# A change to a kernel

A Trainium2 kernel in Tile for eight cores. Each change is traced through the code before it is run; then its result is given, and at the end why.

## The inputs

From the reference program:

~~~python
D_MODEL = 1024
BATCH = 1
SEQ = 2048
DEPTH = 1
HEAD_DIM = 64
D_DIFF = D_MODEL // 2
D_DIL = D_MODEL - D_DIFF
DIFF_V_DIM = 2 * HEAD_DIM
N_HEADS_DIFF = D_DIFF // DIFF_V_DIM
N_HEADS_DIL = D_DIL // HEAD_DIM
D_MIX = D_DIFF + D_DIL
D_IN = 3 * D_DIFF + 3 * D_DIL
DIL_PATTERNS = ((128, 1), (512, 4), (2048, 16))
DIL_BLOCK = 64
Q_BLOCK = 128
D_FF = 4 * D_MODEL
D_PLE = 256
ROPE_THETA = 10000.0
NORM_EPS = 1e-6
SUBLN_EPS = 1e-5
NEG_INF = -1e30
kernel_name = "hybrid_diffattn_dilated_encoder_layer"
_drawn_inputs = setup_float32
def setup_float32(seed: int = 0) -> dict:
    key = jax.random.key(0)
    ks = jax.random.split(key, 20)
    f32 = jnp.float32
    nrm = lambda k, shape, s: jax.random.normal(k, shape, f32) * s
    gain = lambda k, shape: 1.0 + 0.05 * jax.random.normal(k, shape, f32)
    return {
        "x": jax.random.normal(ks[0], (BATCH, SEQ, D_MODEL), f32),
        "p": jax.random.normal(ks[1], (DEPTH, BATCH, SEQ, D_PLE), f32),
        "w_in": nrm(ks[2], (DEPTH, D_MODEL, D_IN), D_MODEL ** -0.5),
        "w_out": nrm(ks[3], (DEPTH, D_MIX, D_MODEL), D_MIX ** -0.5),
        "g_mix": gain(ks[4], (DEPTH, D_MODEL)),
        "lambda_q1": nrm(ks[5], (DEPTH, HEAD_DIM), 0.1),
        "lambda_k1": nrm(ks[6], (DEPTH, HEAD_DIM), 0.1),
        "lambda_q2": nrm(ks[7], (DEPTH, HEAD_DIM), 0.1),
        "lambda_k2": nrm(ks[8], (DEPTH, HEAD_DIM), 0.1),
        "g_subln": gain(ks[9], (DEPTH, DIFF_V_DIM)),
        "g_mlp": gain(ks[10], (DEPTH, D_MODEL)),
        "w_up": nrm(ks[11], (DEPTH, D_MODEL, D_FF), D_MODEL ** -0.5),
        "w_down": nrm(ks[12], (DEPTH, D_FF, D_MODEL), 0.5 * D_FF ** -0.5),
        "g_ple": gain(ks[13], (DEPTH, D_MODEL)),
        "w_ple_gate": nrm(ks[14], (DEPTH, D_MODEL, D_MODEL), D_MODEL ** -0.5),
        "w_ple_proj": nrm(ks[15], (DEPTH, D_PLE, D_MODEL), D_PLE ** -0.5),
        "g_final": gain(ks[16], (D_MODEL,)),
    }
def setup_float32(seed=0):
    import zlib
    import numpy as np
    out = dict(_drawn_inputs(seed))
    spreads = {}
    factors = {'lambda_q1': 8.0, 'lambda_k2': 3.149, 'g_ple': 7.338}
    for name, (base, spread) in spreads.items():
        noise = np.random.default_rng([zlib.crc32(name.encode()), seed]).standard_normal(out[name].shape)
        drawn = base * np.exp(spread * noise) if base else spread * noise
        out[name] = __import__('jax').numpy.asarray(drawn.astype(out[name].dtype))
    for name, factor in factors.items():
        out[name] = (out[name] * factor).astype(out[name].dtype)
    return out
def setup_inputs():
    return {k: jnp.asarray(v).astype(jnp.bfloat16) for k, v in setup_float32(0).items()}
~~~

## The kernel

This version passes the check below. Parts that the changes do not touch are left out, as marked.

~~~python
import math
import numpy as np
import ml_dtypes
import concourse.bass as bass
import concourse.tile as tile
from concourse import mybir
from concourse.replica_groups import get_cc_xor_peer_info
BF = mybir.dt.bfloat16
F = mybir.dt.float32
ACT = mybir.ActivationFunctionType
ALU = mybir.AluOpType
AX = mybir.AxisListType
RG = [list(range(8))]
S = 2048
D = 1024
def input_shard_spec():
    return {
        "x": (None, ("core_a", "core_b", "hbm"), None),
        "p": (None, None, ("core_a", "core_b", "hbm"), None),
    }
def _tables():
    bf = ml_dtypes.bfloat16
# ... lines 23 to 26 left out
    sinT = np.concatenate([-sin, sin, -sin, sin], axis=0)
    big = np.float32(3.3e38)
    pp = np.arange(128)[:, None]
    c = np.arange(256)[None, :]
    m = np.where((c >= pp) & (c <= pp + 128), big, 0.0)
    ma = np.concatenate([m[:, 128:256], m[:, 0:128], m, m, m], axis=1)
    m16 = np.where(np.abs(pp - np.arange(128)[None, :]) <= 64, big, 0.0)
    misc = np.concatenate([np.eye(128), m16, ma], axis=1)
    dl = np.abs(np.arange(3968)[None, :] - 1920 - pp)
    hit = (dl <= 64) | ((dl <= 256) & (dl % 4 == 0)) | ((dl <= 1024) & (dl % 16 == 0))
    win = np.where(hit, big, -big)
    return (
        np.concatenate([cosT, sinT], axis=0).astype(np.float32).astype(bf),
        np.concatenate([np.zeros(256), np.ones(2048), np.zeros(256), np.ones(4096), np.zeros(2048)])[None, :].repeat(2, axis=0).astype(np.float32).astype(bf),
        misc.astype(np.float32).astype(bf),
        win.astype(np.float32).astype(bf),
    )
def kernel(tc, ins, outs):
# ... lines 45 to 48 left out
    trig = nc.inline_tensor(trig_np, name="trig")
    misc_d = nc.inline_tensor(misc_np, name="misc_tab")
    pid = nc.gpsimd.partition_id()
    pid_sp = nc.sync.partition_id()
    KB = 1024
    from contextlib import ExitStack
    with ExitStack() as st:
# ... lines 56 to 58 left out
        sm = st.enter_context(tc.sbuf_pool(name="sm", bufs=4))
        pb = st.enter_context(tc.psum_pool(name="pb", bufs=4))
        po = st.enter_context(tc.psum_pool(name="po", bufs=4))
        dr = st.enter_context(tc.tile_pool(name="dr", bufs=1, space=bass.MemoryType.DRAM))
        def after(inst, prev):
            tc.add_manual_dep(
                inst.ins, prev.ins.name,
                mybir.DependencyInfo(mybir.DependencyClass.NoSync, mybir.DependencyReason.DATA), reason="order")
        loads = []
        def wload(out, in_):
            i = nc.sync.dma_start(out=out, in_=in_)
            loads.append(i)
            if len(loads) > 2:
                tc.add_manual_dep(
                    i.ins, loads[-3].ins.name,
                    mybir.DependencyInfo(mybir.DependencyClass.Sync, mybir.DependencyReason.DATA),
                    reason="bounded prefetch",
                )
            return i
        xin = sb.tile([128, 2, D], BF, name="xin")
        for c in range(2):
            nc.sync.dma_start(out=xin[:, c, :], in_=ins["x"][0, 128 * c:128 * c + 128, :])
        misc = sb.tile([128, 1280], BF, name="misc")
        ident, m16, ma = misc[:, 0:128], misc[:, 128:256], misc[:, 256:1280]
        growa = ov.tile([8, 128], BF, name="growa", offset=121 * KB)
        grow = ov.tile([32, 128], BF, name="grow", offset=122 * KB)
        nc.vector.memset(grow[:], 0.0)
        nc.scalar.dma_start(out=growa[:], in_=ins["g_mix"][0, :].rearrange("(k p) -> k p", p=128))
        nc.scalar.dma_start(out=misc[:, 0:128], in_=misc_d[:, 0:128])
        cs = ov.tile([128, 2, 256], BF, name="cs", offset=123 * KB)
        nc.gpsimd.dma_start(out=cs[:], in_=trig[:, bass.ds(pid * 256, 256)].rearrange("(a p) t -> p a t", a=2))
        win = {}
        order = [("kd", 512), ("qd", 0), ("kg", 2048), ("qg", 1536), ("vg", 2560), ("vd", 1024)]
        for i, (n, c0) in enumerate(order):
            t = ov.tile([128, 8, 512], BF, name=f"win_{n}", offset=8 * KB * i)
            win[n] = t
            for a_, b_ in ((0, 256), (256, 512)) if i == 0 else ((0, 512),):
                wload(t[:, :, a_:b_], ins["w_in"][0, :, c0 + a_:c0 + b_].rearrange("(k p) n -> p k n", p=128))
        nc.sync.dma_start(out=grow[0:8, :], in_=ins["g_mlp"][0, :].rearrange("(k p) -> k p", p=128))
        nc.sync.dma_start(out=grow[8:16, :], in_=ins["g_ple"][0, :].rearrange("(k p) -> k p", p=128))
        nc.sync.dma_start(out=grow[16:17, :], in_=ins["g_subln"][0:1, :])
        nc.sync.dma_start(out=misc[:, 128:1280], in_=misc_d[:, 128:1280])
        lamv = ov.tile([128, 4, 64], BF, name="lamv", offset=117 * KB)
        for i, n in enumerate(["lambda_q1", "lambda_q2", "lambda_k1", "lambda_k2"]):
            nc.sync.dma_start(out=lamv[:, i, :], in_=ins[n][0, :].partition_broadcast(128))
        gfin = sb.tile([128, D], BF, name="gfin")
        nc.sync.dma_start(out=gfin[:], in_=ins["g_final"][:].partition_broadcast(128))
        prow = ov.tile([128, 2, 256], BF, name="prow", offset=116 * KB)
        nc.sync.dma_start(out=prow[:], in_=ins["p"][0, 0].rearrange("(c p) e -> p c e", c=2))
        RX, RO, R4 = 128 * KB, 136 * KB, 64 * KB
        o = RO
        def at(shape, name, dt=BF, **kw):
            nonlocal o
            t = ov.tile(shape, dt, name=name, offset=o, **kw)
            n = 2 if dt == BF else 4
            for d in shape[1:]:
                n *= d
            o += (n + 31) // 32 * 32 * kw.get("bufs", 1)
            return t
        sK = at([64, 8, 2, 256], "sK")
        sQ = at([64, 8, 2, 2, 64], "sQ")
# ... lines 120 to 141 left out
        zt = ov.tile([128, 2, 64], BF, name="zt", offset=120 * KB)
        nc.vector.memset(zt[:], 0.0)
        vpad = dr.tile([2560, 64], BF, name="vpad")
        nc.sync.dma_start(out=Kd[64:66, :], in_=rows[:, 0:2560])
        nc.sync.dma_start(out=rK[64:66].rearrange("p s m r -> p (s m r)"), in_=rows[:, 2560:6656])
        nc.sync.dma_start(out=rQ[64:66].rearrange("p s m c i -> p (s m c i)"), in_=rows[:, 6656:8704])
        nc.sync.dma_start(out=Qd[64:66, :], in_=rows[:, 6656:8704])
        nc.sync.dma_start(out=vpad[0:256, :].rearrange("(t p) d -> p t d", p=128), in_=zt[:])
        nc.sync.dma_start(out=vpad[2304:2560, :].rearrange("(t p) d -> p t d", p=128), in_=zt[:])
        w_ple = ov.tile([128, 2, D], BF, name="w_ple_s", offset=RX + 4 * KB)
        wload(w_ple[:], ins["w_ple_proj"][0].rearrange("(k p) n -> p k n", p=128))
        nc.vector.memset(sV[:, :, :, 128:130], 1.0)
        def late_consts(after):
            def ms(ap, v):
                i = nc.gpsimd.memset(ap, v)
                tc.add_manual_dep(
                    i.ins, after.ins.name,
                    mybir.DependencyInfo(mybir.DependencyClass.Sync, mybir.DependencyReason.DATA), reason="norm first")
            ms(Kd[0:64, 0:256], 0.0)
# ... lines 161 to 168 left out
        gcol = sb.tile([128, 32], F, name="gcol")
        gsub = sb.tile([128, 1], F, name="gsub")
        neglam = sb.tile([128, 1], F, name="neglam")
        def gains(src, lo, n):
            gps = po.tile([128, 32], BF, name="one")
            nc.tensor.transpose(gps[:, 0:n], src[0:n, :], ident[0:n, 0:n])
            nc.vector.tensor_copy(gcol[:, lo:lo + n], gps[:, 0:n])
        def late_gains():
            gains(grow, 8, 24)
            nc.vector.tensor_scalar(gsub[:], gcol[:, 24:25], 1.0 - (0.8 - 0.6), None, op0=ALU.mult)
            lamp = ov.tile([128, 2, 64], F, name="lamp", offset=118 * KB)
            nc.vector.tensor_tensor(lamp[:], lamv[:, 0:2, :], lamv[:, 2:4, :], op=ALU.mult)
            lams = sb.tile([128, 2], F, name="lams")
            nc.vector.tensor_reduce(lams[:], lamp[:], axis=AX.X, op=ALU.add)
            lame = sb.tile([128, 2], F, name="lame")
            nc.scalar.activation(lame[:], lams[:], ACT.Exp)
            lam_init = 0.8 - 0.6 * math.exp(0.0)
            nc.vector.scalar_tensor_tensor(neglam[:], lame[:, 1:2], -lam_init, lame[:, 0:1], op0=ALU.add, op1=ALU.subtract)
        warm = ov.tile([128, 512], BF, name="warm", offset=114 * KB + 512)
        nc.vector.memset(warm[:], 0.0)
        wps = po.tile([128, 512], F, name="one")
        for _ in range(6):
            nc.tensor.matmul(wps[:], warm[:, 0:128], warm[:], start=True, stop=True)
        gains(growa, 0, 8)
        mhalf = sb.tile([128, 4], F, name="mhalf")
        nc.vector.memset(mhalf[:], -0.5)
        def rsqrt(out, in_, eps, n):
            t = sm.tile([128, n], F, name=f"rs_in{n}")
            nc.gpsimd.tensor_scalar(t[:], in_, eps, None, op0=ALU.add)
            return nc.gpsimd.tensor_tensor(out, t[:], mhalf[:, 0:n], op=ALU.pow)
        xT = ov.tile([128, 8, 256], BF, name="xT", offset=RX)
        rx = sb.tile([128, 2], F, name="rx")
        ssx = sm.tile([128, 2], F, name="ssx")
        for c in range(2):
            junk = ov.tile([128, D], BF, name="junk_in", offset=124 * KB)
            sq_i = nc.scalar.activation(junk[:], xin[:, c, :], ACT.Square, scale=1.0 / math.sqrt(D), accum_out=ssx[:, c:c + 1])
        for n in range(2):
            for c in range(2):
                tp = po.tile([128, 4, 128], BF, name="one")
                for k in range(4):
                    nc.tensor.transpose(tp[:, k, :], xin[:, c, 128 * (4 * n + k):128 * (4 * n + k) + 128], ident)
                if n and c:
                    for k in range(4):
                        after(nc.scalar.activation(xT[:, 4 + k, 128:256], tp[:, k, :], ACT.Copy, scale=gcol[:, 4 + k:5 + k]), sq_i)
                    continue
                nc.vector.tensor_tensor(
                    xT[:, 4 * n:4 * n + 4, 128 * c:128 * c + 128], tp[:],
                    gcol[:, 4 * n:4 * n + 4].unsqueeze(2).broadcast_to([128, 4, 128]), op=ALU.mult)
        rx_i = rsqrt(rx[:], ssx[:], 1e-6, 2)
        rhi = sm.tile([128, 2], BF, name="rhi")
        nc.vector.tensor_copy(rhi[:], rx[:])
        rlo = sm.tile([128, 2], BF, name="rlo")
        nc.vector.tensor_tensor(rlo[:], rx[:], rhi[:], op=ALU.subtract)
        rbc = po.tile([128, 2, 128], F, name="one")
        for c in range(2):
            nc.tensor.matmul(rbc[:, c, :], rhi[:, c:c + 1].broadcast_to([128, 128]), ident, start=True, stop=False)
            rbc_mm = nc.tensor.matmul(rbc[:, c, :], rlo[:, c:c + 1].broadcast_to([128, 128]), ident, start=False, stop=True)
        cs2 = sb.tile([128, 2, 256], BF, name="cs2")
        for a in range(2):
            cs2_i = nc.vector.tensor_tensor(cs2[:, a, :], cs[:, a, :], rbc[:].rearrange("p c t -> p (c t)"), op=ALU.mult)
        ropen = [0]
        raws = []
        ones2 = sb.tile([128, 2], BF, name="ones2")
        nc.vector.memset(ones2[:], 0.0)
        nc.vector.memset(ones2[0:64, 0:1], 1.0)
        nc.vector.memset(ones2[64:128, 1:2], 1.0)
        sqs = []
        kd_mm = [None]
        def rope_block(wt):
            i = ropen[0] % 2
            ropen[0] += 1
            raw = ov.tile([128, 4, 256], BF, name=f"raw{ropen[0]}", offset=(48 + 8 * i) * KB)
            sw = ov.tile([128, 4, 256], BF, name=f"sw{ropen[0]}", offset=(50 + 8 * i) * KB)
            m1 = ov.tile([128, 4, 256], BF, name=f"m1{ropen[0]}", offset=(52 + 8 * i) * KB)
            m2 = ov.tile([128, 4, 256], BF, name=f"m2{ropen[0]}", offset=(54 + 8 * i) * KB)
            for hh in range(2):
                e = slice(2 * hh, 2 * hh + 2)
                ps = pb.tile([128, 2, 256], F, name="big")
                for b in range(2):
                    for k in range(8):
                        mm = nc.tensor.matmul(ps[:, b, :], wt[:, k, 128 * (2 * hh + b):128 * (2 * hh + b) + 128], xT[:, k, :], start=(k == 0), stop=(k == 7))
                        if len(raws) < 2 and (hh or b):
                            after(mm, rbc_mm)
                        elif len(raws) == 2:
                            after(mm, kd_mm[0])
                        kd_mm[0] = mm if len(raws) < 2 else kd_mm[0]
                raws.append(nc.scalar.copy(raw[:, e, :], ps[:]))
                sq = ov.tile([128, 2, 256], BF, name="sq", offset=126 * KB, bufs=2)
                nc.scalar.activation(sq[:], raw[:, e, :], ACT.Square)
                sqs.append(sq)
                for g in range(4):
                    i_ = nc.vector.tensor_copy(sw[32 * g:32 * g + 32, e, :], raw[32 * (g ^ 1):32 * (g ^ 1) + 32, e, :])
                    if len(raws) <= 2:
                        after(i_, cs2_i)
                nc.vector.tensor_tensor(m1[:, e, :], raw[:, e, :], cs2[:, 0, :].unsqueeze(1).broadcast_to([128, 2, 256]), op=ALU.mult)
                norm_cols(sq, len(sqs) - 1)
                nc.vector.tensor_tensor(m2[:, e, :], sw[:, e, :], cs2[:, 1, :].unsqueeze(1).broadcast_to([128, 2, 256]), op=ALU.mult)
            return m1, m2
        def a2a(dst, src, pattern):
            with tc.collective(replica_groups=RG, shared_outs=[dst], sems=1) as cc:
                (recv,) = cc.sems
                inc = cc.remote_dma_broadcast_einops(dst, src, remote_sem=recv, rearrange=pattern)
                cc.wait_inc(recv, inc, acquire=[dst])
        PAT = "R p S f -> S p R f"
# ... lines 273 to 279 left out
        def norm_cols(sq, i):
            for b in range(2):
                for c in range(2):
                    nc.tensor.matmul(nps[0][:, c, 2 * (2 * i + b):2 * (2 * i + b) + 2], sq[:, b, 128 * c:128 * c + 128], ones2[:],
                                     start=True, stop=True)
        def norm_flags():
            nm = sm.tile([128, 2], F, name="nm")
            nc.vector.tensor_reduce(nm[:], nps[0][:], axis=AX.X, op=ALU.max)
            nc.vector.tensor_tensor(nm[:], nm[:], rx[:], op=ALU.mult)
            nmb = sm.tile([128, 2], F, name="nmb")
            nc.vector.tensor_tensor(nmb[:], nm[:], rx[:], op=ALU.mult)
            nc.vector.tensor_copy(sVd[:, :, :, 64], nmb[:].unsqueeze(1).broadcast_to([128, 8, 2]))
            nc.vector.tensor_copy(sVd[:, :, :, 65], nmb[:].unsqueeze(1).broadcast_to([128, 8, 2]))
        def v_block(wt, evac):
            for c in range(2):
                ps = po.tile([128, 512], F, name="one")
                for k in range(8):
                    nc.tensor.matmul(ps[:], xT[:, k, 128 * c:128 * c + 128], wt[:, k, :], start=(k == 0), stop=(k == 7))
                evac(c, ps)
        with tc.collective(replica_groups=RG, shared_outs=[dK, dQ, dKg, dQg, dV, dVg], sems=6) as cc:
            incs = {}
            def send(i, dst, src):
                incs[i] = cc.remote_dma_broadcast_einops(dst, src, remote_sem=cc.sems[i], rearrange=PAT)
            def wait(i, dst):
                cc.wait_inc(cc.sems[i], incs[i], acquire=[dst])
            nps[0] = po.tile([128, 2, 32], F, name="one")
            m1, m2 = rope_block(win["kd"])
            sK5 = sK[:].rearrange("p (h u) m r -> p h u m r", u=2)
            for m in range(2):
                q = slice(64 * m, 64 * m + 64)
                nc.vector.tensor_tensor(sK5[:, :, 0, m, :], m1[q], m2[q], op=ALU.add)
            nc.vector.tensor_copy(sK5[:, :, 1, :, :], sK5[:, :, 0, :, :])
            send(0, dK, sK[:].rearrange("p s m r -> p s (m r)"))
            late_consts(rx_i)
            m1, m2 = rope_block(win["qd"])
            for m in range(2):
                q = slice(64 * m, 64 * m + 64)
                for c in range(2):
                    v1 = m1[q, :, 128 * c:128 * c + 128].rearrange("p h (u i) -> p h u i", u=2)
                    v2 = m2[q, :, 128 * c:128 * c + 128].rearrange("p h (u i) -> p h u i", u=2)
                    ov_ = sQ[:, :, m, c, :].rearrange("p (h u) i -> p h u i", u=2)
                    nc.vector.tensor_tensor(ov_, v1, v2, op=ALU.add)
            send(1, dQ, sQ[:].rearrange("p s m c i -> p s (m c i)"))
            for i, n, dst, rdst in ((2, "kg", sDk, dKg), (3, "qg", sDq, dQg)):
                m1, m2 = rope_block(win[n])
                d4 = dst[:].rearrange("p (b u) r -> p b u r", u=2)
                for u in range(2):
                    q = slice(64 * u, 64 * u + 64)
                    nc.vector.tensor_tensor(d4[:, :, u, :], m1[q], m2[q], op=ALU.add)
                send(i, rdst, dst[:])
            norm_flags()
            wait(0, dK)
            wait(1, dQ)
            v_block(win["vg"], lambda c, ps: nc.scalar.activation(
                sVd[:, :, c, 0:64], ps[:].rearrange("p (h d) -> p h d", h=8), ACT.Copy, scale=rx[:, c:c + 1]))
            send(5, dVg, sVd[:].rearrange("p s c d -> p s (c d)"))
            late_gains()
            pT = sb.tile([128, 2, 256], BF, name="pT")
            tp = po.tile([128, 2, 256], BF, name="one")
            for c in range(2):
                for k in range(2):
                    nc.tensor.transpose(tp[:, k, 128 * c:128 * c + 128], prow[:, c, 128 * k:128 * k + 128], ident)
            nc.vector.tensor_copy(pT[:], tp[:])
            def vd_evac(c, ps):
                o_ = sV[:, :, c, 0:128].rearrange("p (h u) d -> p h u d", u=2)
                i_ = ps[:].rearrange("p (h d) -> p h d", h=4).unsqueeze(2).broadcast_to([128, 4, 2, 128])
                nc.scalar.activation(o_, i_, ACT.Copy, scale=rx[:, c:c + 1])
            v_block(win["vd"], vd_evac)
            send(4, dV, sV[:].rearrange("p s c d -> p s (c d)"))
            wait(2, dKg)
# ... lines 350 to 357 left out
        def ple_proj(c, n):
            if n == 0:
                ple[c] = sb.tile([128, D], BF, name=f"ple{c}")
            ps = po.tile([128, 512], F, name="one")
            for k in range(2):
                mm = nc.tensor.matmul(ps[:], pT[:, k, 128 * c:128 * c + 128], w_ple[:, k, 512 * n:512 * n + 512], start=(k == 0), stop=(k == 1))
            nc.vector.tensor_copy(ple[c][:, 512 * n:512 * n + 512], ps[:])
            return mm
        ple = [None, None]
        LIM = 480.0
        fm = sm.tile([128, 1], BF, name="fm")
        nc.vector.tensor_reduce(fm[:], rVd[:, :, 64], axis=AX.X, op=ALU.max)
        fT = po.tile([1, 128], BF, name="one")
        fT_mm = nc.tensor.transpose(fT[:], fm[:], ident)
        f1 = sm.tile([1, 1], F, name="f1")
        nc.vector.tensor_reduce(f1[:], fT[:], axis=AX.X, op=ALU.max)
        fi = sm.tile([1, 1], mybir.dt.int32, name="fi")
        nc.vector.tensor_scalar(fi[:], f1[:], LIM, None, op0=ALU.is_gt)
        after(ple_proj(0, 0), fT_mm)
        ple_proj(0, 1)
        ET = mybir.EngineType
        unsafe = nc.values_load(fi[0:1, 0:1], engines=[ET.PE, ET.DVE, ET.Activation, ET.SP], min_val=0, max_val=1)
        with tc.If(unsafe > 0):
            wtab = ov.tile([128, 3968], BF, name="wtab", offset=0)
            nc.sync.dma_start(out=wtab[:], in_=win_d[:, :])
            tmp = ov.tile([128, 4, 512], F, name="wtmp", offset=8 * KB)
            qc = ov.tile([64, 128], BF, name="qc", offset=o_pt + 10 * KB)
            m1_ = ov.tile([128, 32], F, name="m1_", offset=o_pt + 10 * KB + 768)
            for i in range(16):
                m, c, qt = i // 8, i // 4 % 2, i % 4
                nc.scalar.copy(qc[:].rearrange("p (s i) -> p s i", s=2), rQ[0:64, 2 * qt:2 * qt + 2, m, c, :])
                for g in range(4):
                    ps = pb.tile([128, 512], F, name="big")
                    nc.tensor.matmul(ps[:].rearrange("p (a r) -> p a r", a=2), qc[:], rK[0:64, 2 * g:2 * g + 2, m, :], start=True, stop=True)
                    nc.scalar.copy(tmp[:, g, :], ps[:])
                nc.vector.tensor_reduce(m1_[:, i:i + 1], tmp[:].rearrange("p a b -> p (a b)"), axis=AX.X, op=ALU.max)
            for qt in range(16):
                for g in range(4):
                    ps = pb.tile([128, 512], F, name="big")
                    nc.tensor.matmul(ps[:], Qd[0:64, 128 * qt:128 * qt + 128], Kd[0:64, 256 + 512 * g:768 + 512 * g], start=True, stop=True)
                    w0 = 1920 - 128 * qt + 512 * g
                    nc.vector.tensor_tensor(tmp[:, g, :], ps[:], wtab[:, w0:w0 + 512], op=ALU.min)
                nc.vector.tensor_reduce(m1_[:, 16 + qt:17 + qt], tmp[:].rearrange("p a b -> p (a b)"), axis=AX.X, op=ALU.max)
            mhl = ov.tile([128, 2, 32], BF, name="mhl", offset=o_pt + 10 * KB + 896)
            nc.vector.tensor_scalar(mhl[:, 0, :], m1_[:], -1.0, None, op0=ALU.mult)
            nc.vector.scalar_tensor_tensor(mhl[:, 1, :], m1_[:], -1.0, mhl[:, 0, :], op0=ALU.mult, op1=ALU.subtract)
            z = ov.tile([128, 66], BF, name="z", offset=o_pt + 11 * KB)
            nc.vector.memset(z[:], 0.0)
            for i in range(32):
                nc.vector.tensor_copy(z[:, 64:66], mhl[:, :, i])
                row = po.tile([66, 128], F, name="one")
                nc.tensor.matmul(row[:], z[:], ident, start=True, stop=True)
                if i < 16:
                    m, c, qt = i // 8, i // 4 % 2, i % 4
                    nc.scalar.copy(rQ[64:66, 2 * qt:2 * qt + 2, m, c, :], row[64:66, :].rearrange("p (s i) -> p s i", s=2))
                else:
                    nc.scalar.copy(Qd[64:66, 128 * (i - 16):128 * (i - 16) + 128], row[64:66, :])
        w_out = ov.tile([128, 8, D], BF, name="w_out_s", offset=RO)
        for hh in range(2):
            i_ = wload(w_out[:, 4 * hh:4 * hh + 4, :], ins["w_out"][0, 512 * hh:512 * hh + 512, :].rearrange("(k p) n -> p k n", p=128))
            if hh == 0:
                tc.add_manual_dep(
                    i_.ins, vst.ins.name,
                    mybir.DependencyInfo(mybir.DependencyClass.Sync, mybir.DependencyReason.DATA), reason="exchange first")
        w_up = []
        for i in range(8):
            t = ov.tile([128, 8, 512], BF, name=f"w_up{i}", offset=8 * KB * i)
            w_up.append(t)
            wload(t[:], ins["w_up"][0, :, 512 * i:512 * i + 512].rearrange("(k p) n -> p k n", p=128))
        rO = []
        last_so = [None]
        pending = []
        mix_in = []
        def diff_attn(c, hook=None, fill=None):
            accs = [po.tile([128, 3, 129], F, name="one") for _ in range(3)]
            first = [None] * 3
            def acc(i):
                return accs[i // 3][:, i % 3, :]
            seq = [None]
            def chain(i):
                if seq[0] is not None:
                    after(i, seq[0])
                seq[0] = i
            def scores(t):
                r, j = t // 2, t % 2
                pts, mms = [], []
                for m in range(2):
                    sp = pb.tile([128, 512], F, name="big")
                    mms.append(nc.tensor.matmul(
                        sp[:].rearrange("p (s i) -> p s i", s=8),
                        rK[:, r, m, 128 * j:128 * j + 128], rQ[:, :, m, c, :], start=True, stop=True))
                    pt = ov.tile([128, 512], BF, name="pt", offset=o_pt, bufs=8)
                    nc.scalar.activation(pt[:], sp[:], ACT.Exp, scale=0.125)
                    pts.append(pt)
                return pts, mms
            nxt = None if fill is None else scores(0)
            for t in range(16):
                if hook is not None:
                    hook(t)
                r, j = t // 2, t % 2
                ordered = fill is not None and t >= 10
                if fill is None:
                    pts, _ = scores(t)
                else:
                    pts = nxt[0]
                    if t < 15:
# ... lines 464 to 467 left out
                for qt in range(4):
                    for m in range(2):
                        b = (2 * qt + m) // 3
                        mm = nc.tensor.matmul(
                            acc(2 * qt + m), pts[m][:, 128 * qt:128 * qt + 128], rV[:, r, j, 0:129],
                            start=(first[b] is None), stop=(t == 15), skip_group_check=True)
                        if first[b] is None:
                            first[b] = mm
                        elif t == 0:
                            after(mm, first[b])
                        if ordered:
                            chain(mm)
            if fill is not None:
                for i in fill(15):
                    chain(i)
            aS = ov.tile([128, 9, 129], F, name=f"aS{c}", offset=RX if c == 0 else 99 * KB)
            for b in range(3):
                n = 3 if b < 2 else 2
                if b == 1:
                    e_ = nc.vector.tensor_copy(aS[:, 3 * b:3 * b + n, :], accs[b][:, 0:n, :])
                else:
                    nc.scalar.copy(aS[:, 3 * b:3 * b + n, :], accs[b][:, 0:n, :])
            if mix_in:
                after(e_, mix_in[-1])
            return aS
        class Norm:
            def __init__(self, c, aS):
                self.c, self.aS = c, aS
                self.od = ov.tile([128, 4, 128], F, name="od", offset=o_pt + 8 * KB)
                self.ss = sm.tile([128, 4], F, name="ss4")
            def gains(self, order=lambda i: i):
                self.rl = sm.tile([128, 9], F, name="rl")
                order(nc.vector.reciprocal(self.rl[:, 0:8].unsqueeze(2), self.aS[:, 0:8, 128:129]))
                self.rl2 = sm.tile([128, 4], F, name="rl2")
                order(nc.vector.tensor_scalar(self.rl2[:], self.rl[:, 0:8].rearrange("p (q m) -> p q m", m=2)[:, :, 1], neglam[:], None, op0=ALU.mult))
            def piece(self, qt, order=lambda i: i):
                aS, od, ss = self.aS, self.od, self.ss
                t2 = wk.tile([128, 128], F, name="t2")
                order(nc.vector.tensor_scalar(t2[:], aS[:, 2 * qt + 1, 0:128], self.rl2[:, qt:qt + 1], None, op0=ALU.mult))
                order(nc.vector.scalar_tensor_tensor(od[:, qt, :], aS[:, 2 * qt, 0:128], self.rl[:, 2 * qt:2 * qt + 1], t2[:], op0=ALU.mult, op1=ALU.add))
                junk = wk.tile([128, 128], BF, name="junk128", bufs=1)
                if self.c == 0:
                    order(nc.vector.scalar_tensor_tensor(junk[:], od[:, qt, :], 1.0 / 128.0, od[:, qt, :], op0=ALU.mult, op1=ALU.mult, accum_out=ss[:, qt:qt + 1]))
                else:
                    nc.scalar.activation(junk[:], od[:, qt, :], ACT.Square, scale=1.0 / math.sqrt(128.0), accum_out=ss[:, qt:qt + 1])
            def root(self):
                self.rs = sm.tile([128, 4], F, name="rs4")
                rsqrt(self.rs[:], self.ss[:], 1e-5, 4)
            def scaled(self, order=lambda i: i):
                on = ov.tile([128, 4, 128], BF, name="on", offset=o_pt + 10 * KB)
                order(nc.vector.tensor_tensor(on[:], self.od[:], self.rs[:].unsqueeze(2).broadcast_to([128, 4, 128]), op=ALU.mult))
                return on
        def diff_send(c, on):
            tp = pb.tile([128, 512], BF, name="big") if c == 0 else po.tile([128, 512], BF, name="one")
            for qt in range(4):
                nc.tensor.transpose(tp[:, 128 * qt:128 * qt + 128], on[:, qt, :], ident)
            so = ov.tile([128, 8, 64], BF, name="so", offset=o_pt + 11 * KB)
            last_so[0] = nc.vector.tensor_scalar(so[:].rearrange("p s i -> p (s i)"), tp[:], gsub[:], None, op0=ALU.mult)
            ro = sb.tile([128, 8, 64], BF, name=f"ro{c}")
            a2a(ro[:], so[:], "R p S f -> S p R f")
            rO.append(ro)
        dil_last = [None]
        def dil_attn(mid):
            acc = [po.tile([128, 512], F, name="one") for _ in range(4)]
            first = [None] * 4
            def kslice(c0, step):
                return Kd[:, c0:c0 + 127 * step + 1:step]
            def qslice(c0, step, n):
                return Qd[:, c0:c0 + (n - 1) * step + 1:step]
            tiles = []
# ... lines 538 to 555 left out
            for ti, (dil, g) in enumerate(tiles):
                mid(ti, mins)
                sp = pb.tile([128, 512], F, name="big")
# ... lines 559 to 565 left out
                pt_ = ov.tile([128, 512], BF, name="pt", offset=o_pt, bufs=8)
# ... lines 567 to 601 left out
            dN = ov.tile([128, 2, 512], F, name="dN", offset=R4 + 8 * KB)
            dL = ov.tile([128, 2, 512], F, name="dL", offset=o_v16)
# ... lines 604 to 608 left out
            def finish(c):
                rl = ov.tile([128, 2, 2, 128], F, name="rlD", offset=o_pt + 8 * KB)
                nc.vector.reciprocal(rl[:], d4[1][:, :, :, c, :])
                sD = ov.tile([64, 8, 128], BF, name=f"sDo{c}", offset=R4 + 2 * c * KB)
                for u in range(2):
                    q = slice(64 * u, 64 * u + 64)
                    dil_last[0] = nc.vector.tensor_tensor(sD[:, 4 * u:4 * u + 4, :].rearrange("p (j s) r -> p j s r", j=2), d4[0][q, :, :, c, :], rl[q],
                                            op=ALU.mult)
                rD = ov.tile([64, 8, 128], BF, name=f"rDo{c}", offset=R4 + (4 + 2 * c) * KB)
                a2a(rD[:], sD[:], "R p S f -> S p R f")
                return rD
            return finish
        mixD = [None, None]
        def mix(c, rD):
            mixD[c] = sb.tile([128, 4, 128], BF, name=f"mixD{c}")
            r4 = rD[:].rearrange("p (j u) r -> p j u r", u=2)
            nc.vector.tensor_copy(mixD[c][0:64], r4[:, :, 0, :])
            mix_in.append(nc.vector.tensor_copy(mixD[c][64:128], r4[:, :, 1, :]))
# ... lines 627 to 629 left out
        def transpose_half(hb, n, gbase, dst, tp=None):
            if tp is None:
                tp = po.tile([128, 4, 128], BF, name="one")
            mms = [nc.tensor.transpose(tp[:, k, :], hb[:, 128 * k:128 * k + 128], ident) for k in range(4)]
            g = gcol[:, gbase + 4 * n:gbase + 4 * n + 4].unsqueeze(2).broadcast_to([128, 4, 128])
            nc.vector.tensor_tensor(dst[:, 4 * n:4 * n + 4, :], tp[:], g, op=ALU.mult)
            return mms
        r2 = [None, None]
        def out_mm(c, n, ks, ps):
            mms = []
            for k in ks:
                lhsT = rO[c][:, 2 * k:2 * k + 2, :].rearrange("p s i -> p (s i)") if k < 4 else mixD[c][:, k - 4, :]
                mms.append(nc.tensor.matmul(ps[:], lhsT, w_out[:, k, 512 * n:512 * n + 512], start=(k == 0), stop=(k == 7)))
            return mms
        def out_add(c, n, ps):
            if h[c] is None:
                h[c] = sb.tile([128, D], F, name=f"h{c}")
                hT[c] = wk.tile([128, 8, 128], BF, name="hT")
            s_ = slice(512 * n, 512 * n + 512)
            hb = wk.tile([128, 512], BF, name="hb")
            nc.vector.tensor_tensor(hb[:], ps[:], xin[:, c, s_], op=ALU.add)
            nc.vector.tensor_tensor(h[c][:, s_], ps[:], xin[:, c, s_], op=ALU.add)
            return hb
        def out_half(c, n):
            ps = po.tile([128, 512], F, name="one")
            mm = out_mm(c, n, range(8), ps)[-1]
            return mm, transpose_half(out_add(c, n, ps), n, 8, hT[c])[-1]
        class OutFill:
            def __call__(self, t):
                if t == 10:
                    self.ps = po.tile([128, 512], F, name="one")
# ... lines 661 to 665 left out
                if t == 12:
                    return transpose_half(self.hb, 0, 8, hT[0], pb.tile([128, 4, 128], BF, name="big"))
                if t == 13:
                    self.ps = po.tile([128, 512], F, name="one")
# ... lines 670 to 674 left out
                return transpose_half(self.hb, 1, 8, hT[0], pb.tile([128, 4, 128], BF, name="big"))
        def sumsq(c):
            ss = sm.tile([128, 2], F, name="ss2")
            for n in range(2):
                junk = wk.tile([128, 512], BF, name="junk512", bufs=1)
                nc.scalar.activation(junk[:], h[c][:, 512 * n:512 * n + 512], ACT.Square, scale=1.0 / math.sqrt(D), accum_out=ss[:, n:n + 1])
            return ss
        def out_norm(c):
            ss = sumsq(c)
            t = sm.tile([128, 1], F, name="r2in")
            nc.vector.tensor_scalar(t[:], ss[:, 0:1], ss[:, 1:2], 1e-6, op0=ALU.add, op1=ALU.add)
            r2[c] = sb.tile([128, 1], F, name=f"r2_{c}")
            nc.vector.reciprocal(r2[c][:], t[:])
        def up(c, mid=None):
            uT[c] = ov.tile([128, 32, 128], BF, name=f"uT{c}", offset=RX if c == 0 else RO)
            for f in range(8):
                if mid is not None:
                    mid(f)
                ps = po.tile([128, 4, 128], F, name="one")
# ... lines 694 to 707 left out
                rl = wk.tile([128, 4, 128], BF, name="relu")
                nc.scalar.activation(rl[:], ps[:], ACT.Relu)
                nc.vector.tensor_tensor(uT[c][:, 4 * f:4 * f + 4, :], rl[:], rl[:], op=ALU.mult)
        DN = list(range(8, 16)) + list(range(0, 8)) + list(range(16, 32))
# ... lines 712 to 714 left out
        def down(c):
            parts = [(0, 512), (512, 1024)] if c == 0 else [(0, 512), (512, 768), (768, 1024)]
            def spare():
                return pb.tile([128, 4, 128], BF, name="big") if c else None
            hT2[c] = wk.tile([128, 8, 128], BF, name="hT")
            ss = sm.tile([128, 3], F, name="ss2")
            hb = None
            for i, (a_, b_) in enumerate(parts):
                ps = pb.tile([128, b_ - a_], F, name="big")[:]
# ... lines 724 to 728 left out
                if i < 2:
                    hb = wk.tile([128, 512], BF, name="hb")
                nc.vector.scalar_tensor_tensor(hb[:, a_ % 512:a_ % 512 + b_ - a_], ps, r2[c][:], h[c][:, a_:b_], op0=ALU.mult, op1=ALU.add)
                nc.vector.scalar_tensor_tensor(h[c][:, a_:b_], ps, r2[c][:], h[c][:, a_:b_], op0=ALU.mult, op1=ALU.add)
                junk = wk.tile([128, 512], BF, name="junk512", bufs=1)
                nc.scalar.activation(junk[:, 0:b_ - a_], h[c][:, a_:b_], ACT.Square, scale=1.0 / math.sqrt(D), accum_out=ss[:, i:i + 1])
            t = sm.tile([128, 1], F, name="rgin")
# ... lines 736 to 738 left out
            rg[c] = sm.tile([128, 1], F, name="rg")
            nc.gpsimd.tensor_tensor(rg[c][:], t[:], mhalf[:, 0:1], op=ALU.pow)
            return mm, lambda: transpose_half(hb, 1, 16, hT2[c], spare())
        GROUPS = [[[1, 2, 3], [4, 5, 6, 7]], [[1], [2, 4], [5, 6], [3], [7]]]
        GP = [(256 * i, 256 * i + 256) for i in range(4)]
        def gate_mm(c, i, kk):
            a_, b_ = GP[i]
            if kk == 0:
                gps_[c][i] = po.tile([128, b_ - a_], F, name="one")
            return [nc.tensor.matmul(gps_[c][i][:], hT2[c][:, k, :], w_gate[:, k, a_:b_], start=(k == 0), stop=(k == 7))
                    for k in range(4 * kk, 4 * kk + 4)]
        def gate_post(c, cc, sems):
            sg = ov.tile([128, D], BF, name=f"sg{c}", offset=RO + (12 + 2 * c) * KB)
            hg = ov.tile([128, D], F, name=f"hg{c}", offset=32 * KB + 4 * c * KB)
            ss = sm.tile([128, 4], F, name="ss3")
            for i, (a_, b_) in enumerate(GP):
# ... lines 755 to 758 left out
                junk = wk.tile([128, 512], BF, name="junk512", bufs=1)
# ... lines 760 to 765 left out
            t = sm.tile([128, 1], F, name="rgin")
            nc.gpsimd.tensor_scalar(t[:], ss[:, 0:1], ss[:, 3:4], 1e-6, op0=ALU.add, op1=ALU.add)
            r = sm.tile([128, 1], F, name="rg")
            nc.gpsimd.tensor_tensor(r[:], t[:], mhalf[:, 0:1], op=ALU.pow)
            ob = ov.tile([128, D], BF, name=f"ob{c}", offset=RO + (8 + 2 * c) * KB)
# ... lines 771 to 793 left out
        def ple_hook(t):
            if t == 1:
                ple_proj(1, 0)
                ple_proj(1, 1)
# ... lines 798 to 800 left out
            def order(i):
                after(i, mins[-2])
# ... lines 803 to 815 left out
        def load_dn(i):
            t = ov.tile([128, 4, D], BF, name=f"w_dn{i}", offset=(64 + 8 * i) * KB)
            w_dn[i] = t
            return wload(t[:], ins["w_down"][0, 512 * i:512 * i + 512, :].rearrange("(k p) n -> p k n", p=128))
        def held_dn(i, prev):
            d = load_dn(i)
            tc.add_manual_dep(
                d.ins, prev.ins.name,
                mybir.DependencyInfo(mybir.DependencyClass.Sync, mybir.DependencyReason.DATA), reason="exchange first")
        rDs = [None, None]
        def hook(t):
            if t == 1:
                rDs[0] = dil_finish(0)
                mix(0, rDs[0])
                held_dn(2, mix_in[0])
        aS1 = diff_attn(1, hook=hook, fill=OutFill())
        out_norm(0)
        def up_mid(f):
            if f == 2:
                rDs[1] = dil_finish(1)
                for i in (3, 1, 0):
                    held_dn(i, dil_last[0])
            if f == 4:
                norm1 = Norm(1, aS1)
                norm1.gains()
                for qt in range(4):
                    norm1.piece(qt)
                norm1.root()
                diff_send(1, norm1.scaled())
# ... lines 845 to 847 left out
        w_gate = sb.tile([128, 8, D], BF, name="w_gate_s")
        for hh in range(2):
# ... lines 850 to 854 left out
        _, fin = down(0)
        up(1, lambda f: fin() if f == 1 else None)
        gas = [[], []]
        for c in range(2):
            o = 16 * c
            for i, g in enumerate(GROUPS[c]):
                gas[c].append(ov.tile([128, len(g), D], BF, name=f"ga{c}{i}", offset=o * KB))
# ... lines 862 to 876 left out
~~~

## The check

Each version is built for the chip and then run in the instruction-level simulator with its race detector on. The run must end, and the outputs must be finite and agree with the reference within bounds. A version can fail by a data race, a semaphore race, a deadlock, NaN or inf, wrong values, a read of memory that it has not written, or a refusal by the build. The simulator fills memory that was never written with NaN and refuses most reads of bytes that still belong to an earlier tile. Tile gives a tile its slot at its first write; tiles of one tag take their slots in the order in which the code first writes them, while other ready work may be reordered; a deadlock over slots is found when the kernel is built. The race detector takes semaphore waits and drains, with what follows from them, as order. Queue order serves between TensorE's matmuls and transposes, except in the row-tile case below; on another engine it does not order a compute instruction's write after an earlier compute instruction's read, whatever the distance. It also counts as data races, when nothing orders them, two engines on one PSUM bank and 32-partition quadrant, reads included; two matmuls from different row tiles of one tiling mode into one bank and quadrant; and two Pool instructions in which different Q7 cores both read or both write the same 16 partitions, the cores being counted from each operand's start partition. A wait on an engine's compute instruction covers its earlier compute instructions. Most reads of SBUF or PSUM bytes last written under another tensor's name are refused, padding included.

## Change 1, to the kernel above

~~~diff
--- before.py
+++ after.py
@@ -83,8 +83,8 @@
         growa = ov.tile([8, 128], BF, name="growa", offset=121 * KB)
         grow = ov.tile([32, 128], BF, name="grow", offset=122 * KB)
         nc.vector.memset(grow[:], 0.0)
+        nc.scalar.dma_start(out=misc[:, 0:128], in_=misc_d[:, 0:128])
         nc.scalar.dma_start(out=growa[:], in_=ins["g_mix"][0, :].rearrange("(k p) -> k p", p=128))
-        nc.scalar.dma_start(out=misc[:, 0:128], in_=misc_d[:, 0:128])
         cs = ov.tile([128, 2, 256], BF, name="cs", offset=123 * KB)
         nc.gpsimd.dma_start(out=cs[:], in_=trig[:, bass.ds(pid * 256, 256)].rearrange("(a p) t -> p a t", a=2))
         win = {}
@@ -92,8 +92,11 @@
         for i, (n, c0) in enumerate(order):
             t = ov.tile([128, 8, 512], BF, name=f"win_{n}", offset=8 * KB * i)
             win[n] = t
-            for a_, b_ in ((0, 256), (256, 512)) if i == 0 else ((0, 512),):
-                wload(t[:, :, a_:b_], ins["w_in"][0, :, c0 + a_:c0 + b_].rearrange("(k p) n -> p k n", p=128))
+            if i == 0:
+                for j in range(4):
+                    loads.append(nc.sync.dma_start(out=t[:, 2 * j:2 * j + 2, :], in_=ins["w_in"][0, 256 * j:256 * j + 256, c0:c0 + 512].rearrange("(k p) n -> p k n", p=128)))
+            else:
+                wload(t[:], ins["w_in"][0, :, c0:c0 + 512].rearrange("(k p) n -> p k n", p=128))
         nc.sync.dma_start(out=grow[0:8, :], in_=ins["g_mlp"][0, :].rearrange("(k p) -> k p", p=128))
         nc.sync.dma_start(out=grow[8:16, :], in_=ins["g_ple"][0, :].rearrange("(k p) -> k p", p=128))
         nc.sync.dma_start(out=grow[16:17, :], in_=ins["g_subln"][0:1, :])
@@ -189,7 +192,6 @@
         wps = po.tile([128, 512], F, name="one")
         for _ in range(6):
             nc.tensor.matmul(wps[:], warm[:, 0:128], warm[:], start=True, stop=True)
-        gains(growa, 0, 8)
         mhalf = sb.tile([128, 4], F, name="mhalf")
         nc.vector.memset(mhalf[:], -0.5)
         def rsqrt(out, in_, eps, n):
@@ -199,21 +201,36 @@
         xT = ov.tile([128, 8, 256], BF, name="xT", offset=RX)
         rx = sb.tile([128, 2], F, name="rx")
         ssx = sm.tile([128, 2], F, name="ssx")
-        for c in range(2):
+        def square_x(c):
             junk = ov.tile([128, D], BF, name="junk_in", offset=124 * KB)
-            sq_i = nc.scalar.activation(junk[:], xin[:, c, :], ACT.Square, scale=1.0 / math.sqrt(D), accum_out=ssx[:, c:c + 1])
-        for n in range(2):
-            for c in range(2):
-                tp = po.tile([128, 4, 128], BF, name="one")
+            return nc.scalar.activation(junk[:], xin[:, c, :], ACT.Square, scale=1.0 / math.sqrt(D), accum_out=ssx[:, c:c + 1])
+        prev = square_x(0)
+        for n, c in ((0, 0), (1, 0), (0, 1), (1, 1)):
+            tp = po.tile([128, 4, 128], BF, name="one")
+            for k in range(4):
+                nc.tensor.transpose(tp[:, k, :], xin[:, c, 128 * (4 * n + k):128 * (4 * n + k) + 128], ident)
+            if (n, c) == (0, 0):
+                gains(growa, 0, 8)
+            if (n, c) == (0, 1):
                 for k in range(4):
-                    nc.tensor.transpose(tp[:, k, :], xin[:, c, 128 * (4 * n + k):128 * (4 * n + k) + 128], ident)
-                if n and c:
-                    for k in range(4):
-                        after(nc.scalar.activation(xT[:, 4 + k, 128:256], tp[:, k, :], ACT.Copy, scale=gcol[:, 4 + k:5 + k]), sq_i)
-                    continue
-                nc.vector.tensor_tensor(
-                    xT[:, 4 * n:4 * n + 4, 128 * c:128 * c + 128], tp[:],
-                    gcol[:, 4 * n:4 * n + 4].unsqueeze(2).broadcast_to([128, 4, 128]), op=ALU.mult)
+                    i_ = nc.scalar.activation(xT[:, k, 128:256], tp[:, k, :], ACT.Copy, scale=gcol[:, k:k + 1])
+                    after(i_, prev)
+                    prev = i_
+                continue
+            nc.vector.tensor_tensor(
+                xT[:, 4 * n:4 * n + 4, 128 * c:128 * c + 128], tp[:],
+                gcol[:, 4 * n:4 * n + 4].unsqueeze(2).broadcast_to([128, 4, 128]), op=ALU.mult)
+        after(square_x(1), prev)
+        kd_ps = [pb.tile([128, 2, 256], F, name="big") for _ in range(2)]
+        kd_mm = [[None, None], None]
+        for k in range(8):
+            for hh in range(2):
+                for b in range(2):
+                    mm = nc.tensor.matmul(kd_ps[hh][:, b, :], win["kd"][:, k, 128 * (2 * hh + b):128 * (2 * hh + b) + 128], xT[:, k, :],
+                                          start=(k == 0 and b == 0), stop=(k == 7), skip_group_check=True)
+                    if kd_mm[1] is not None:
+                        after(mm, kd_mm[1])
+                    kd_mm[1] = mm
         rx_i = rsqrt(rx[:], ssx[:], 1e-6, 2)
         rhi = sm.tile([128, 2], BF, name="rhi")
         nc.vector.tensor_copy(rhi[:], rx[:])
@@ -221,7 +238,8 @@
         nc.vector.tensor_tensor(rlo[:], rx[:], rhi[:], op=ALU.subtract)
         rbc = po.tile([128, 2, 128], F, name="one")
         for c in range(2):
-            nc.tensor.matmul(rbc[:, c, :], rhi[:, c:c + 1].broadcast_to([128, 128]), ident, start=True, stop=False)
+            i_ = nc.tensor.matmul(rbc[:, c, :], rhi[:, c:c + 1].broadcast_to([128, 128]), ident, start=True, stop=False)
+            after(i_, kd_mm[1])
             rbc_mm = nc.tensor.matmul(rbc[:, c, :], rlo[:, c:c + 1].broadcast_to([128, 128]), ident, start=False, stop=True)
         cs2 = sb.tile([128, 2, 256], BF, name="cs2")
         for a in range(2):
@@ -233,8 +251,7 @@
         nc.vector.memset(ones2[0:64, 0:1], 1.0)
         nc.vector.memset(ones2[64:128, 1:2], 1.0)
         sqs = []
-        kd_mm = [None]
-        def rope_block(wt):
+        def rope_block(wt, done=None):
             i = ropen[0] % 2
             ropen[0] += 1
             raw = ov.tile([128, 4, 256], BF, name=f"raw{ropen[0]}", offset=(48 + 8 * i) * KB)
@@ -243,15 +260,15 @@
             m2 = ov.tile([128, 4, 256], BF, name=f"m2{ropen[0]}", offset=(54 + 8 * i) * KB)
             for hh in range(2):
                 e = slice(2 * hh, 2 * hh + 2)
-                ps = pb.tile([128, 2, 256], F, name="big")
-                for b in range(2):
-                    for k in range(8):
-                        mm = nc.tensor.matmul(ps[:, b, :], wt[:, k, 128 * (2 * hh + b):128 * (2 * hh + b) + 128], xT[:, k, :], start=(k == 0), stop=(k == 7))
-                        if len(raws) < 2 and (hh or b):
-                            after(mm, rbc_mm)
-                        elif len(raws) == 2:
-                            after(mm, kd_mm[0])
-                        kd_mm[0] = mm if len(raws) < 2 else kd_mm[0]
+                if done is not None:
+                    ps = done[hh]
+                else:
+                    ps = pb.tile([128, 2, 256], F, name="big")
+                    for b in range(2):
+                        for k in range(8):
+                            mm = nc.tensor.matmul(ps[:, b, :], wt[:, k, 128 * (2 * hh + b):128 * (2 * hh + b) + 128], xT[:, k, :], start=(k == 0), stop=(k == 7))
+                            if len(raws) == 2:
+                                after(mm, rbc_mm)
                 raws.append(nc.scalar.copy(raw[:, e, :], ps[:]))
                 sq = ov.tile([128, 2, 256], BF, name="sq", offset=126 * KB, bufs=2)
                 nc.scalar.activation(sq[:], raw[:, e, :], ACT.Square)
@@ -303,7 +320,7 @@
             def wait(i, dst):
                 cc.wait_inc(cc.sems[i], incs[i], acquire=[dst])
             nps[0] = po.tile([128, 2, 32], F, name="one")
-            m1, m2 = rope_block(win["kd"])
+            m1, m2 = rope_block(win["kd"], kd_ps)
             sK5 = sK[:].rearrange("p (h u) m r -> p h u m r", u=2)
             for m in range(2):
                 q = slice(64 * m, 64 * m + 64)
~~~

### Trace

1. The diff, hunk by hunk.
 - The two ACT-queue loads, `misc[:, 0:128]` and `growa`, swap places.
 - `win_kd` is loaded in four pieces `t[:, 2 * j:2 * j + 2, :]` appended to `loads` without `wload`. The other five weights keep `wload`.
 - `gains(growa, 0, 8)` moves from before the x transposes to inside the first transpose trip (`po` tag "one", `gcol[:, 0:8]`).
 - The loop order becomes (0,0), (1,0), (0,1), (1,1). The ACT evacuation moves from (1,1) to (0,1), and `square_x(1)` is issued after it.
 - The 32 kd matmuls move ahead of the rsqrt, into two `pb` tiles `kd_ps`, k-outer, with `start=(k == 0 and b == 0)`.
 - `rbc` is ordered after the last kd matmul.
 - `rope_block` gains `done`, and its ordering edges change. The kd call passes `kd_ps`.

2. The DMA swap. `ident` is `misc[:, 0:128]` and `growa` is a separate tile at 121 KB, so neither load reads what the other writes. Their readers, the transposes, get their waits from Tile. This closes on the disjoint tiles.

3. Do the kd pieces cover `win_kd`? Piece j reads rows 256j to 256j+255 viewed as `(k p) n -> p k n` with p=128, so k has size 2, matching `t[:, 2j:2j+2, :]`. For j=0, k covers 0 and 1, rows 0 to 255. For j=2, k covers 4 and 5, rows 512 to 767. For j=3, k covers 6 and 7, rows 768 to 1023. Columns are c0=512 to 1023, the same 512 as the former halves. Every byte is written once, under the name `win_kd`.

4. Does the bounded prefetch still index safely? After four raw appends, the qd load makes `loads` length 5, and `loads[-3]` is kd piece 2. The kg load waits on piece 3, the qg load on qd. Every edge points to an earlier DMA on the same issuer, so no cycle arises.

5. `po` slots, four of them. First writes in code order: `wps`, tp(0,0), `gps`, tp(1,0), tp(0,1), tp(1,1), `rbc`, `nps[0]`.
 - tp(0,1) can take the slot of `wps`: its only accessors are the six warm matmuls.
 - tp(1,1) can take the slot of `gps`, which the `gcol` copy frees; the `gps` transpose needs `growa` and `ident` only.
 - `rbc` can take the slot of tp(0,0), free after its DVE multiply, which needs `gcol`.
 - `nps[0]` can take the slot of tp(1,0), free after its DVE multiply.
 No slot waits for a later tile.

6. Is `gcol` written before its readers? In trip (0,0) the four transposes come first, then `gains`, then the DVE multiply by `gcol[:, 0:4]`. Trip (1,0) reads `gcol[:, 4:8]`. Trip (0,1) reads `gcol[:, k:k + 1]` for k=0..3 as an fp32 [128,1] scale. All follow the copy in code order, so Tile sees a RAW edge. `late_gains` writes columns from 8 up.

7. Is `xT` fully and correctly covered? (0,0): k 0..3, columns 0:128. (1,0): k 4..7, columns 0:128. (0,1): ACT writes `xT[:, k, 128:256]`, k 0..3. (1,1): DVE writes k 4..7, columns 128:256. The transposed source is `xin[:, c, 128 * (4n + k)...]`, which matches each. An ACT read of bf16 from PSUM into SBUF is legal by the Trainium skill's PSUM page. Each tp has its own bank and its four transposes all precede its reader, so Tile serialises PE against the reader.

8. Can the ACT chain lock? The edges are `square_x(0)`, four copies, `square_x(1)`. The copies need tp(0,1) and `gcol`; neither needs `ssx`. `ssx` column 1 is needed by the Pool rsqrt, which follows. `junk_in` is written twice at 124 KB to 126 KB, between `cs` ending at 124 KB and `sq` starting at 126 KB, with the footprint unchanged.

9. The accumulation flags deserve the most care. Each `kd_ps` tile is 2*256*4 = 2048 bytes, one bank, holding two groups. Does the b=1 group lose or inherit something?
 - k=0, hh=0, b=0 has start=True: it clears the bits of the bank on all four quadrants and overwrites columns 0..255.
 - k=0, hh=0, b=1 has start=False: its bits are clear, so it overwrites columns 256..511 and sets them.
 - k=0, hh=1 does the same in the other bank.
 - k=3: all start=False, bits set, so each adds.
 - k=7, hh=1, b=1 ends the set with stop=True.
 The Trainium skill's PSUM page gives exactly this idiom for two groups in one bank with disjoint columns. A start=True on b=1 would have cleared b=0, but none is given.

10. Could the scheduler move b=1 ahead of the start matmul? `kd_mm = [[None, None], None]`, and `kd_mm[1]` is set to each `mm`, with `after(mm, kd_mm[1])` on the next. All 32 form one chain in code order. The skill's PSUM page says matmuls start and complete in program order, so bit clearing precedes. `skip_group_check=True` is what `diff_attn` also passes for its interleaved groups.

11. Evacuation. `rope_block(win["kd"], kd_ps)` sets `ps = done[hh]`, then `nc.scalar.copy(raw[:, e, :], ps[:])`. All matmuls into that tile precede it in code, so the copy waits for both halves. Tile hh holds heads 2hh and 2hh+1, as the columns `128 * (2 * hh + b)` show; `e` is the same pair.

12. Is there a cycle through `rbc`? `rbc` follows the last kd matmul, which needs `xT` and `win_kd`. Neither needs `rx`. `cs2_i` needs `rbc`; the `sw` copies follow `cs2_i`. The qd matmuls with `len(raws) == 2` follow `rbc_mm`. At qd hh=0, `raws` has two entries, so all 16 get the edge; at hh=1 it has three. Every edge points backwards in code.

13. Inside `rbc`, c=1's start=True shares a bank with c=0, whose `rlo` matmul is start=False. Could c=1 start before c=0's second matmul and clear its bits? The printed text gives no explicit edge between them. Both `rhi` matmuls merely gain a common predecessor, the last kd matmul, while `rhi` and `rlo` come from DVE as before. The change removes no edge between the two matmuls of the pair. Whether Tile orders the pair is not decided by a changed line.

14. `pb` slots: `kd_ps` takes two of four and qd the other two. kg then waits for the ACT copies of kd, which wait on nothing in kg. First writes follow code order: `kd_ps[0]`, `kd_ps[1]`, then qd.

15. Names. `sq_i` is dropped and `kd_mm` changes form; no printed line uses the old ones. `rx_i`, `cs2_i` and `rbc_mm` are still set. `late_consts` is partly left out, but it is called with `rx_i`, which survives. The later `growa` read meets no printed tile overlaying 121 KB.

16. Weighing. The riskiest new access is the b=1, k=0 matmul without start into a shared bank. It is closed by `start=(k == 0 and b == 0)` together with the `kd_mm[1]` chain. The residual doubt is the `rbc` order of step 13, which is no worse than before. The forecast is a pass.

Verdict before the run: it passes the check (chance of passing: 88 in 100).

### Result

The version passed the check.

## Why change 1 passed

A near version read memory that it had not written, or went out of bounds:

~~~text
concourse.bass_interp.WorkerFailure: Worker process crashed during simulation: 1 (exit code 1), 2 (exit code 1), 3 (exit code 1), 4 (exit code 1), 5 (exit code 1), 6 (exit code 1), 7 (exit code 1), 8 (exit code 1)
Worker 1 raised RuntimeError: Attempt to read data for sbuf tensor gcol_184 (id: 37) accessed memory that's uninitialized
(The other workers' errors are in this exception's `raised`, and on stderr.)
~~~

From that version to this one:

~~~diff
--- before.py
+++ after.py
@@ -210,5 +210,5 @@
             for k in range(4):
                 nc.tensor.transpose(tp[:, k, :], xin[:, c, 128 * (4 * n + k):128 * (4 * n + k) + 128], ident)
-            if (n, c) == (1, 0):
+            if (n, c) == (0, 0):
                 gains(growa, 0, 8)
             if (n, c) == (0, 1):
~~~

The place that broke in the near version was the moved `gains(growa, 0, 8)`, the only printed write of `gcol[:, 0:8]`. It now stands inside the transpose loop under `if (n, c) == (0, 0):`. In that first trip it is traced before the multiply `gcol[:, 4 * n:4 * n + 4].unsqueeze(2).broadcast_to([128, 4, 128])`, which reads columns 0 to 3. Trip (1, 0) then reads columns 4 to 7, and trip (0, 1) reads `scale=gcol[:, k:k + 1]`.

The near version had `if (n, c) == (1, 0):`. Its first trip multiplied by `gcol[:, 0:4]` before the code had written any of `gcol`. Tile derives a read-after-write edge only from a write traced earlier, so that read waited for no write of `gcol`. The simulator stopped with "Attempt to read data for sbuf tensor gcol_184 (id: 37) accessed memory that's uninitialized". The message names the tensor, not the instruction; the (0, 0) multiply is the only read of `gcol` traced before that write.

The other risk is the pair of groups in each `kd_ps` bank. `start=(k == 0 and b == 0)` with the `kd_mm[1]` chain makes b=0 clear the bank's bits first; b=1 then overwrites columns 256 to 511 at k=0 and adds from k=1. The PSUM page gives this idiom for disjoint columns.

On a chip. No chip run of this version is shown, and a pass in the simulator leaves that open.

The trace in hindsight. Step 6 decided it: it placed `gains` before the first `gcol` reader in trip (0, 0), which is what the near version lacked. Steps 9 and 10 closed the shared-bank risk.

Step 15 is false in "meets no printed tile overlaying 121 KB": `load_dn` prints `w_dn{i}` at `offset=(64 + 8 * i) * KB`, 8 KB per partition, so i=7 spans 120 KB to 128 KB and covers `growa`. The call for i=7 is not printed; `load_dn` is defined long after the `growa` read is traced, so the moved read still comes first.

Step 15 partly rested on omitted `late_consts` lines. Step 13 left the `rbc` order open; the simulator pass shows this run's values agreed, with no general order proved. Step 16 ranked the start flag riskiest, whereas the near run failed on the `gains` position, which step 16 does not mention.

To carry over. When a change moves a tile's first write into a loop under a trip condition, check that the write is traced before the first read of those columns, because Tile derives a read-after-write edge only from a write traced earlier.
